# A change to a kernel

A Trainium2 kernel in Tile for eight cores. Each change is traced through the code before it is run; then its result is given, and at the end why.

## The inputs

From the reference program:

~~~python
D_MODEL = 1024
BATCH = 1
SEQ = 512
DEPTH = 1
ATTN_HEADS = 8
KV_HEADS = 2
HEAD_DIM = 64
Q_PER_KV = ATTN_HEADS // KV_HEADS
ATTN_WIDTH = ATTN_HEADS * HEAD_DIM
KV_WIDTH = KV_HEADS * HEAD_DIM
SSM_WIDTH = D_MODEL - ATTN_WIDTH
SSM_GROUP = 16
SSM_GROUPS = SSM_WIDTH // SSM_GROUP
SSM_STATE = 64
CMP_BLOCK = 32
CMP_STRIDE = 16
CMP_HIDDEN = 256
SEL_BLOCK = 64
SEL_TOPN = 16
WINDOW = 512
Q_BLOCK = 128
FORCE_SCORE = 1.0e4
ROPE_THETA = 10000.0
FFN_DIM = 2816
CONV_WIDTH = 3
NORM_EPS = 1e-6
IN_WIDTH = ATTN_WIDTH + 6 * KV_WIDTH + 3 * ATTN_HEADS + SSM_WIDTH
kernel_name = "hymba_nsa_s5_convffn_layer"
_first_inputs = setup_float32
_narrow_inputs = setup_float32
~~~

The reference program's inputs, by name, type and shape, before any split over the cores:

~~~text
x: bfloat16 [1, 512, 1024]
c: bfloat16 [1, 1024]
norm1_g: bfloat16 [1, 1024]
norm2_g: bfloat16 [1, 1024]
normf_g: bfloat16 [1024]
w_ada: bfloat16 [1, 1024, 6144]
b_ada: bfloat16 [1, 6144]
w_in: bfloat16 [1, 1024, 1816]
pe_k: bfloat16 [1, 32, 64]
pe_v: bfloat16 [1, 32, 64]
w_ck1: bfloat16 [1, 2048, 256]
w_ck2: bfloat16 [1, 256, 64]
w_cv1: bfloat16 [1, 2048, 256]
w_cv2: bfloat16 [1, 256, 64]
lam_re: bfloat16 [1, 32, 64]
lam_im: bfloat16 [1, 32, 64]
log_step: bfloat16 [1, 32]
b_re: bfloat16 [1, 32, 64, 16]
b_im: bfloat16 [1, 32, 64, 16]
c_re: bfloat16 [1, 32, 16, 64]
c_im: bfloat16 [1, 32, 16, 64]
d_skip: bfloat16 [1, 32, 16]
w_glu: bfloat16 [1, 512, 512]
b_glu: bfloat16 [1, 512]
attn_norm_g: bfloat16 [1, 512]
ssm_norm_g: bfloat16 [1, 512]
w_o: bfloat16 [1, 1024, 1024]
w_up: bfloat16 [1, 1024, 5632]
conv_w: bfloat16 [1, 3, 5632]
conv_b: bfloat16 [1, 5632]
w_down: bfloat16 [1, 2816, 1024]
~~~

## The kernel

This version passes the check below. Parts that the changes do not touch are left out, as marked.

~~~python
import math
import numpy as np
import ml_dtypes
import concourse.bass as bass
from concourse import mybir
from concourse.kernels.custom_comms.mesh import tile_mesh_allgather_device, tile_mesh_alltoall_device
BF = mybir.dt.bfloat16
F32 = mybir.dt.float32
HF = mybir.dt.float16
I32 = mybir.dt.int32
AF = mybir.ActivationFunctionType
ALU = mybir.AluOpType
AX = mybir.AxisListType
G8 = [list(range(8))]
EPS = 1e-6
NEG = -1.0e30
F = 2816
FS = 352
MULTS = list(range(9)) + list(range(7, -1, -1)) + [8 * (k + 1) for k in range(64)]
NM = len(MULTS)
MESH = ("core_a", "core_b", "hbm")
GC = 0.7978845608028654
def input_shard_spec():
    return {
        "lam_re": (None, MESH, None),
        "lam_im": (None, MESH, None),
        "log_step": (None, MESH),
        "b_re": (None, MESH, None, None),
        "b_im": (None, MESH, None, None),
        "c_re": (None, MESH, None, None),
        "c_im": (None, MESH, None, None),
        "d_skip": (None, MESH, None),
        "w_down": (None, MESH, None),
    }
def _const_a():
    ident = np.eye(128)
# ... lines 37 to 47 left out
    return np.concatenate([ident, rm, mask, cm.reshape(128, 128), np.tile(np.eye(64), (2, 2)), np.tile(rm[:64, :64], (2, 2))], 1)
def _const_b():
    half = 32
    inv = np.power(10000.0, -np.arange(half) * 2.0 / 64)
    ang = np.arange(512)[None, :] * inv[:, None]
    return np.concatenate([np.tile(np.cos(ang), (4, 1)), np.tile(np.sin(ang), (4, 1))], 1)
def kernel(tc, ins, outs):
    nc = tc.nc
    class Ordered:
        def __init__(self, eng):
            self.eng = eng
        def __getattr__(self, name):
            fn = getattr(self.eng, name)
            def call(*args, **kw):
                r = fn(*args, **kw)
                if hasattr(r, "ins"):
                    tc.keep_in_program_order(r)
                return r
            return call
    V = Ordered(nc.vector)
    A = Ordered(nc.scalar)
    T = Ordered(nc.tensor)
    G = Ordered(nc.gpsimd)
# ... lines 71 to 73 left out
    mu_d = nc.inline_tensor(np.tile(np.array(MULTS, np.float32), (128, 1)), name="const_m")
    with tc.sbuf_pool(name="sb", bufs=1) as sb, tc.sbuf_pool(name="wk", bufs=2) as wk, \
            tc.psum_pool(name="ps", bufs=6) as pp, tc.psum_pool(name="pq", bufs=2) as pq, nc.allow_non_contiguous_dma(reason="small vectors"), \
            nc.allow_low_precision(reason="16-bit operands"):
        def psum(name, dt=F32, pool=None):
            return (pool or pp).tile([128, 512 if dt is F32 else 1024], dt, name=name, tag="ps" if pool is None else "pq")
        pid = nc.sync.partition_id()
        kvj = pid // 4
        S = Ordered(nc.sync)
        def load(shape, src, name, eng=None, dt=BF, **kw):
            t = sb.tile(shape, dt, name=name, **kw)
            (eng or S).dma_start(out=t[:], in_=src)
            return t
        A.preload_act_table(AF.Exp)
        ca = load([128, 768], ca_d[:], "ca", A)
        ident, rm, maskd, cmask = ca[:, 0:128], ca[:, 128:256], ca[:, 256:384], ca[:, 384:512]
# ... lines 90 to 94 left out
        xt = sb.tile([128, 4, 1024], BF, name="xt", tag="t8b")
# ... lines 96 to 98 left out
        r1 = sb.tile([72, 128], BF, name="r1")
        S.dma_start(out=r1[0:8, :], in_=ins["norm1_g"][0].rearrange("(a b) -> a b", b=128))
        S.dma_start(out=r1[8:56, :], in_=ins["b_ada"][0].rearrange("(a b) -> a b", b=128))
        r2 = sb.tile([64, 128], BF, name="r2")
        Bt = sb.tile([128, 2, 2, 16], BF, name="Bt")
        lsr = sb.tile([2, 2], BF, name="lsr")
        dsk = sb.tile([128, 1], BF, name="dsk")
        G.dma_start(out=lsr[:], in_=ins["log_step"][0].rearrange("(a b) -> a b", b=2))
        lam4 = sb.tile([4, 128], BF, name="lam4")
# ... lines 108 to 117 left out
        epsc = sb.tile([128, 1], F32, name="epsc")
        V.memset(epsc[:], EPS)
        ones = sb.tile([128, 128], BF, name="ones")
        V.memset(ones[:], 1.0)
        bpad = sb.tile([128, 2, 2, 240], BF, name="bpad")
        V.memset(bpad[:], 0.0)
        se = sb.tile([128, 4, 240], BF, name="se")
        st = sb.tile([128, 8, 112], BF, name="st")
        V.memset(se[64:128], 0.0)
        V.memset(st[:], 0.0)
        Sp = sb.tile([128, 2, 2, 64], BF, name="Sp")
        V.memset(Sp[:], 0.0)
        r3 = sb.tile([8, 384], BF, name="r3")
        V.memset(r3[:], 0.0)
        vsb = sb.tile([128, 4, 2, 65], BF, name="vsb")
        V.memset(vsb[:, :, :, 64:65], 1.0)
        vcm = sb.tile([31, 65], HF, name="vcm")
        V.memset(vcm[:, 64:65], 1.0)
        dmy = sb.tile([128, 8], F32, name="dmy")
        ident16 = sb.tile([128, 128], HF, name="ident16")
        def rsq(out, in_, scale, nm):
            A.activation(out, in_, AF.Abs_reciprocal_sqrt, scale=scale, bias=epsc[0:out.shape[0], 0:1])
        def tr_rows(src, nrow, name):
            p_ = psum("p" + name, BF)
            T.transpose(p_[:, 0:nrow], src, ident[0:nrow, 0:nrow])
            t = sb.tile([128, nrow], F32, name=name)
            A.copy(t[:], p_[:, 0:nrow])
            return t
        cs = sb.tile([128, 8], HF, name="cs")
        ce = sb.tile([128, 8], F32, name="ce")
# ... lines 148 to 154 left out
        def ada(w, ncol, name):
            p_ = psum("pa" + name)
            for i in range(ncol):
                for k in range(8):
                    T.matmul(p_[:, i:i + 1], lhsT=w[:, k, 128 * i:128 * i + 128], rhs=cs[:, k:k + 1],
                             start=(k == 0), stop=(k == 7))
            mine = sb.tile([128, ncol], F32, name="mine" + name)
            V.tensor_copy(mine[:], p_[:, 0:ncol])
            return mine
        def ag(mine, ncol, name):
            every = sb.tile([128, 8, ncol], F32, name="every" + name)
            tile_mesh_allgather_device(tc, every[:], mine[:], "R p f -> S p R f", replica_groups=G8)
            return every
        wm = psum("wm", pool=pq)
        def warm(n, ap, w=None):
            for i in range(n):
                T.matmul((w or wm)[:], lhsT=ap[:, 0:128], rhs=ap, start=True, stop=True)
        lsw = sb.tile([2, 128], BF, name="lsw")
        step = sb.tile([128, 2], F32, name="step")
        lam = sb.tile([128, 4], F32, name="lam")
        lr, li = lam[:, 0:2], lam[:, 2:4]
        mlth = sb.tile([128, 2, 2], F32, name="mlth")
        mag = sb.tile([128, 2, 17], F32, name="mag")
        ang = sb.tile([128, 2, 2, NM], F32, name="ang")
        rnd = sb.tile([128, 2 * 2 * NM], F32, name="rnd")
        angf = ang[:].rearrange("p a b c -> p (a b c)")
        MAGIC = 12582912.0
        ss = sb.tile([128, 2, 4], F32, name="ss")
        xsq = sb.tile([128, 1024], BF, name="xsq")
        win = sb.tile([128, 8, 516], BF, name="win")
        def xstat(m):
            A.activation(xsq[:, 0:512], xt[:, m, 0:512], AF.Square, accum_out=ss[:, 0, m:m + 1])
            V.scalar_tensor_tensor(xsq[:, 512:1024], xt[:, m, 512:1024], 1.0, xt[:, m, 512:1024], op0=ALU.mult, op1=ALU.mult,
                                   accum_out=ss[:, 1, m:m + 1])
# ... lines 189 to 195 left out
        def ldwin(lst):
            for off, src, n in lst:
                S.dma_start(out=win[:, :, off:off + n], in_=wv[:, :, bass.ds(src, n)])
# ... lines 199 to 203 left out
        r4 = sb.tile([32, 128], BF, name="r4")
        S.dma_start(out=r4[:, 0:64], in_=ins["pe_k"][0])
        S.dma_start(out=r4[:, 64:128], in_=ins["pe_v"][0])
        w1c = sb.tile([128, 32, 256], BF, name="w1c", tag="t16")
        S.dma_start(out=w1c[0:64], in_=ins["w_ck1"][0].rearrange("(i d) h -> d i h", d=64))
        S.dma_start(out=w1c[64:128], in_=ins["w_cv1"][0].rearrange("(i d) h -> d i h", d=64))
        wck2 = load([128, 2, 64], ins["w_ck2"][0].rearrange("(a p) d -> p a d", p=128), "wck2")
        wcv2 = load([128, 2, 64], ins["w_cv2"][0].rearrange("(a p) d -> p a d", p=128), "wcv2")
        wa2 = load([128, 8, 512], wav[:, :, bass.ds(pid * 512 + 2048, 512)], "wa2")
        S.dma_start(out=r1[56:64, :], in_=ins["norm2_g"][0].rearrange("(a b) -> a b", b=128))
        S.dma_start(out=r1[64:72, :], in_=ins["normf_g"].rearrange("(a b) -> a b", b=128))
        wg = load([128, 4, 512], ins["w_glu"][0].rearrange("(p g) n -> p g n", g=4), "wg")
        mixv = sb.tile([128, 3, 4], BF, name="mixv")
        S.dma_start(out=mixv[:, 0], in_=ins["attn_norm_g"][0].rearrange("(p g) -> p g", g=4))
        S.dma_start(out=mixv[:, 1], in_=ins["ssm_norm_g"][0].rearrange("(p g) -> p g", g=4))
        S.dma_start(out=mixv[:, 2], in_=ins["b_glu"][0].rearrange("(p g) -> p g", g=4))
        xo = load([64, 1024], ins["x"][0][bass.ds(pid * 64, 64), :], "xo")
        wos = load([128, 4, 1024], ins["w_o"][0][512:1024].rearrange("(p g) n -> p g n", g=4), "wos")
        woa = sb.tile([128, 4, 1024], BF, name="woa")
        wdn = sb.tile([128, 3, 1024], BF, name="wdn")
        wup = sb.tile([128, 8, 2 * FS], BF, name="wup")
# ... lines 225 to 245 left out
        rr = sb.tile([128, 4], F32, name="rr")
# ... lines 247 to 251 left out
        dr = sb.tile([128, 4, 128], HF, name="dr")
# ... lines 253 to 255 left out
        n1g, bada = c1[:, 0:8], c1[:, 8:56]
        A.activation(angf, angf, AF.Sin, scale=6.283184)
        mod1 = sb.tile([128, 16], F32, name="mod1")
        V.tensor_add(mod1[:], ev1[:].rearrange("p a b -> p (a b)"), bada[:, 0:16])
        sh1 = mod1[:, 0:8]
        G1 = sb.tile([128, 8], F32, name="G1")
        V.scalar_tensor_tensor(G1[:], mod1[:, 8:16], 1.0, n1g, op0=ALU.add, op1=ALU.mult)
        hT = sb.tile([128, 8, 512], HF, name="hT", tag="t8a")
        pA = psum("pA", pool=pq)
        def zk(p, i, k):
            T.matmul(p[:], lhsT=win[:, k, i * 128:i * 128 + 128], rhs=hT[:, k], start=(k == 0), stop=(k == 7))
        def hx(dt):
            p_ = psum("pxt")
            for m in range(4):
                T.matmul(p_[:, m * 128:m * 128 + 128], lhsT=xt[:, m, dt * 128:dt * 128 + 128], rhs=dr[:, m], start=True, stop=True)
            if dt % 2 == 0:
                V.tensor_scalar(hT[:, dt], p_[:], G1[:, dt:dt + 1], sh1[:, dt:dt + 1], op0=ALU.mult, op1=ALU.add)
            else:
                A.activation(hT[:, dt], p_[:], AF.Identity, scale=G1[:, dt:dt + 1], bias=sh1[:, dt:dt + 1])
# ... lines 275 to 279 left out
        dsf = sb.tile([128, 1], F32, name="dsf")
        V.tensor_copy(dsf[64:128], dsk[64:128])
        dsd = sb.tile([128, 64], BF, name="dsd")
# ... lines 283 to 285 left out
        E = G
        sn, co = ang[:, 0], ang[:, 1]
        Pre = sb.tile([128, 2, 17], F32, name="Pre")
        Pim = sb.tile([128, 2, 17], F32, name="Pim")
        E.tensor_mul(Pre[:], mag[:], co[:, :, 0:17])
        E.tensor_mul(Pim[:], mag[:], sn[:, :, 0:17])
        def small(name, shape=(128, 2)):
            return sb.tile(list(shape), F32, name=name)
# ... lines 294 to 307 left out
        def b3(ap, n):
            return ap.unsqueeze(2).to_broadcast([128, 2, n])
        Bre, Bim = Bt[:, 0], Bt[:, 1]
        bb = sb.tile([128, 2, 2, 16], F32, name="bb")
        tb = sb.tile([128, 2, 16], F32, name="tb")
        tb2 = sb.tile([128, 2, 16], F32, name="tb2")
# ... lines 314 to 320 left out
        def outer(eng, o, ar, ai, br, bi, n, kind, nm):
            x0 = wk.tile([128, 2, n, 16], F32, name="x0" + nm, tag="ox0")
            x1 = wk.tile([128, 2, n, 16], F32, name="x1" + nm, tag="ox1")
            def pb(ap):
                return ap.unsqueeze(3).to_broadcast([128, 2, n, 16])
            def cbc(ap):
                return ap.unsqueeze(2).to_broadcast([128, 2, n, 16])
# ... lines 328 to 337 left out
        Vm = sb.tile([128, 2, 2, 144], BF, name="Vm")
        Wt = sb.tile([128, 2, 2, 128], BF, name="Wt")
        outer(E, Wt[:, 0].rearrange("p a b -> p (a b)"), Pre[:, :, 9:17], Pim[:, :, 9:17], bb[:, 0], bb[:, 1], 8, "re", "c")
        outer(V, Wt[:, 1].rearrange("p a b -> p (a b)"), Pre[:, :, 9:17], Pim[:, :, 9:17], bb[:, 0], bb[:, 1], 8, "im", "d")
        zA = sb.tile([64, 512], HF, name="zA")
        uT = sb.tile([128, 512], BF, name="uT")
        zB = sb.tile([128, 512], HF, name="zB")
        zC = sb.tile([64, 512], HF, name="zC")
        C2 = sb.tile([128, 512], HF, name="C2")
        qr = sb.tile([128, 512], HF, name="qr")
        kr = sb.tile([128, 512], HF, name="kr")
        def rope_mul(z, n, nm):
            a_ = wk.tile([128, 512], HF, name="ra" + nm, tag="ra")
            b_ = wk.tile([128, 512], HF, name="rb" + nm, tag="rb")
            V.tensor_mul(b_[0:n], z[:], sinT[0:n])
            V.tensor_mul(a_[0:n], z[:], cosT[0:n])
            return a_, b_
        def rope_mm(ab, n, w0, w1, dst, m, nm):
            p_ = psum("prot" + nm)
            T.matmul(p_[0:m], lhsT=w1, rhs=ab[1][0:n], start=True, stop=False)
            T.matmul(p_[0:m], lhsT=w0, rhs=ab[0][0:n], start=False, stop=True)
            A.copy(dst, p_[0:m])
# ... lines 360 to 372 left out
        U = sb.tile([128, 4, 64], BF, name="U")
        V.tensor_copy(U[:].rearrange("p a b -> p (a b)"), pU[:, 0:256])
        rope_mm(abq, 64, eye2[0:64], rot2[0:64], qr[:], 128, "q")
        p_ = psum("pwt", BF)
# ... lines 377 to 379 left out
        Ws = sb.tile([128, 2, 2, 128], BF, name="Ws")
# ... lines 381 to 387 left out
        p_ = psum("ppe", BF)
        T.transpose(p_[:, 0:32], r4[:], ident[0:32, 0:32])
        peT = sb.tile([128, 32], HF, name="peT")
# ... lines 391 to 399 left out
        outer(V, Vm[:, 1].rearrange("p a b -> p (a b)"), Pre[:, :, 0:9], Pim[:, :, 0:9], Cre, Cim, 9, "nim", "b")
        rope_mm(abk, 128, ident, rm, kr[:], 128, "k")
        In = sb.tile([128, 2, 2, 64], F32, name="In")
        V.tensor_copy(In[:].rearrange("p a b c -> p (a b c)"), pI[:, 0:256])
        ck, sk = co[:, :, 17:81], sn[:, :, 17:81]
        za = sb.tile([128, 2, 2, 64], F32, name="za")
        zt = sb.tile([128, 2, 64], F32, name="zt")
        zt2 = sb.tile([128, 2, 64], F32, name="zt2")
# ... lines 408 to 413 left out
        zs = sb.tile([128, 2, 2, 64], F32, name="zs")
        for ri in range(2):
            for gp in range(2):
                V.tensor_tensor_scan(zs[:, ri, gp], mag[:, gp, 8:9].to_broadcast([128, 64]), za[:, ri, gp], 0.0, op0=ALU.mult, op1=ALU.add)
        V.tensor_mul(za[:, 0], zs[:, 0], ck)
        V.tensor_mul(zt[:], zs[:, 1], sk)
        V.tensor_sub(Sp[:, 0, :, 1:64], za[:, 0, :, 0:63], zt[:, :, 0:63])
        G.tensor_mul(za[:, 1], zs[:, 1], ck)
        G.tensor_mul(zt2[:], zs[:, 0], sk)
        G.tensor_add(Sp[:, 1, :, 1:64], za[:, 1, :, 0:63], zt2[:, :, 0:63])
        toep = sb.tile([128, 4, 128], BF, name="toep")
        pTs = [psum("pT0"), psum("pT1")]
        for g in range(4):
            gp, g2 = g // 2, g % 2
            h = slice(64 * g2, 64 * g2 + 64)
            for tau in range(8):
                for ri in range(2):
                    T.matmul(pTs[g2][:, gp * 128 + 16 * tau:gp * 128 + 128], lhsT=bpad[h, ri, gp, 112 - 16 * tau:240 - 16 * tau],
                             rhs=Vm[h, ri, gp, 0:128 - 16 * tau], start=(tau == 0 and ri == 0), stop=(tau == 7 and ri == 1),
                             skip_group_check=True)
        for g2 in range(2):
            A.copy(toep[:, g2:4:2], pTs[g2][:, 0:256].rearrange("p (a b) -> p a b", a=2))
        f01 = sb.tile([128, 2, 512], HF, name="f01")
        for e in range(2):
            V.tensor_tensor(out=f01[:, e].rearrange("p (n i) -> p n i", i=16), in0=C2[:].rearrange("p (n i) -> p n i", i=16),
                            in1=peT[:, 16 * e:16 * e + 16].unsqueeze(1).to_broadcast([128, 32, 16]), op=ALU.add)
        gat = sb.tile([128, 4, 3], F32, name="gat")
        for m in range(4):
            p_ = psum("pD")
            for k in range(8):
                T.matmul(p_[:, 0:131], lhsT=hT[:, k, m * 128:m * 128 + 128], rhs=win[:, k, 384:515], start=(k == 0), stop=(k == 7))
            A.copy(vsb[:, m, :, 0:64], p_[:, 0:128].rearrange("p (a b) -> p a b", a=2))
            V.tensor_scalar(gat[:, m], p_[:, 128:131], -1.0, 80.0, op0=ALU.mult, op1=ALU.min)
        mine2 = ada(wa2, 4, "2")
        ev2 = ag(mine2, 4, "2")
        pYs = [psum("pY0"), psum("pY1")]
        for g in range(4):
            gp, g2 = g // 2, g % 2
            h = slice(64 * g2, 64 * g2 + 64)
            o_ = pYs[g2][:, gp * 64:gp * 64 + 64]
            T.matmul(o_, lhsT=toep[:, g], rhs=U[:, g], start=True, stop=False)
            T.matmul(o_, lhsT=Vm[h, 0, gp, 16:144], rhs=Sp[h, 0, gp], start=False, stop=False)
            T.matmul(o_, lhsT=Vm[h, 1, gp, 16:144], rhs=Sp[h, 1, gp], start=False, stop=True)
        Yc = sb.tile([128, 4, 64], BF, name="Yc")
        for g2 in range(2):
            A.copy(Yc[:, g2:4:2], pYs[g2][:, 0:128].rearrange("p (a b) -> p a b", a=2))
        A.activation(dmy[:, 5:6], Yc[:, 0, 0:1], AF.Gelu_apprx_tanh)
        nmx = sb.tile([128, 2, 4], F32, name="nmx")
        dgn = sb.tile([128, 2, 512], BF, name="dgn")
        def smax(m):
            n = (m + 1) * 128
            ps2 = []
            for b in range(2):
                p_ = psum("pS")
                h = slice(64 * b, 64 * b + 64)
                T.matmul(p_[:, 0:n], lhsT=qr[h, m * 128:n], rhs=kr[h, 0:n], start=True, stop=False, skip_group_check=True)
                ps2.append(p_)
            for b in range(2):
                p_ = ps2[b]
                T.matmul(p_[:, m * 128:n], lhsT=ident, rhs=maskd, start=False, stop=True, skip_group_check=True)
            for b in range(2):
                V.tensor_reduce(nmx[:, b, m:m + 1], ps2[b][:, 0:n], axis=AX.X, op=ALU.max, negate=True)
            V.tensor_scalar(dgn[:, 0, m * 128:n], ident, nmx[:, 0, m:m + 1], None, op0=ALU.mult)
            A.activation(dgn[:, 1, m * 128:n], ident, AF.Copy, scale=nmx[:, 1, m:m + 1])
        smax(3)
        smax(2)
        pG = psum("pG")
        T.matmul(pG[64:128, :], lhsT=dsd[64:128], rhs=uT[64:128], start=True, stop=False, skip_group_check=True)
        for tau in range(8):
            for g in range(4):
                T.matmul(pG[64:128, tau:512:8], lhsT=st[:, tau, 48 - 16 * g:112 - 16 * g], rhs=Yc[:, g],
                         start=False, stop=(tau == 7 and g == 3), skip_group_check=True)
        ysend = sb.tile([128, 8, 64], BF, name="ysend")
        A.activation(ysend[64:128].rearrange("p a b -> p (a b)"), pG[64:128], AF.Gelu_apprx_tanh)
        yR = sb.tile([128, 4, 64], BF, name="yR")
        tile_mesh_alltoall_device(tc, yR[:], ysend[64:128], "R (c g) S F -> S (R c) g F", {"g": 4}, replica_groups=G8)
        V.tensor_copy(woa[64:65, 0, 0:1], ysend[64:65, 0, 0:1])
        S.dma_start(out=woa[:], in_=ins["w_o"][0][0:512].rearrange("(p g) n -> p g n", g=4))
        for av in range(2):
            S.dma_start(out=r3[4 * av:4 * av + 3, 0:FS], in_=ins["conv_w"][0][:, bass.ds(pid * FS + av * F, FS)])
            S.dma_start(out=r3[4 * av + 3:4 * av + 4, 0:FS], in_=ins["conv_b"][:, bass.ds(pid * FS + av * F, FS)])
        S.dma_start(out=wdn[:, 0:2], in_=ins["w_down"][0][0:256].rearrange("(a p) d -> p a d", p=128))
        S.dma_start(out=wdn[0:96, 2], in_=ins["w_down"][0][256:352])
        wuv = ins["w_up"][0].rearrange("(k p) n -> p k n", p=128)
        S.dma_start(out=wup[:, :, 0:FS], in_=wuv[:, :, bass.ds(pid * FS, FS)])
        S.dma_start(out=wup[:, :, FS:2 * FS], in_=wuv[:, :, bass.ds(pid * FS + F, FS)])
        smax(1)
        smax(0)
        pkv = [psum("pk", pool=pq), psum("pv", pool=pq)]
        for hh in range(2):
            for i in range(32):
                for p_, s in ((pkv[0], slice(0, 64)), (pkv[1], slice(64, 128))):
                    T.matmul(p_[:, hh * 32:hh * 32 + 31], lhsT=w1c[s, i, hh * 128:hh * 128 + 128],
                             rhs=f01[s, i // 16, i:i + 16 * 30 + 1:16], start=(i == 0), stop=(i == 31))
        hg = sb.tile([128, 2, 2, 31], HF, name="hg")
        for e in range(2):
            A.activation(hg[:, e], pkv[e][:, 0:64].rearrange("p (a b) -> p a b", a=2)[:, :, 0:31], AF.Gelu_apprx_tanh)
        A.activation(dmy[:, 4:5], hg[:, 0, 0, 0:1], AF.Exp, scale=0.0)
        p_ = psum("pck")
        p2_ = psum("pcv")
        for hh in range(2):
            T.matmul(p_[0:64, 0:31], lhsT=wck2[:, hh], rhs=hg[:, 0, hh], start=(hh == 0), stop=(hh == 1))
            T.matmul(p2_[0:31, 0:64], lhsT=hg[:, 1, hh], rhs=wcv2[:, hh], start=(hh == 0), stop=(hh == 1))
        kcT = sb.tile([64, 31], HF, name="kcT")
        V.tensor_copy(kcT[:], p_[0:64, 0:31])
        V.tensor_copy(vcm[:, 0:64], p2_[0:31, 0:64])
        A.activation(gat[:], gat[:], AF.Exp)
        def bc(ap, n=8):
            return ap.unsqueeze(2).to_broadcast([128, n, 64])
        def tb8(ap, n=8):
            return ap.unsqueeze(1).to_broadcast([128, n, 64])
        def v8(p, n=8):
            return p[:, 0:64 * n].rearrange("p (a b) -> p a b", a=n)
        def sqrtn(in_, scale, nm):
            t_ = sb.tile([128, 64], F32, name="sqn" + nm)
            A.activation(t_[:], in_, AF.Abs_reciprocal_sqrt, scale=scale, bias=epsc[:, 0:1])
            return t_
        p_ = psum("pxo", BF)
        for dt in range(8):
            T.transpose(p_[:, dt * 64:dt * 64 + 64], xo[:, dt * 128:dt * 128 + 128], ident[0:64, 0:64])
        xoT = sb.tile([128, 8, 64], F32, name="xoT")
        c5 = tr_rows(r1[:], 72, "c5")
        n2g, nfg = c5[:, 56:64], c5[:, 64:72]
        A.copy(xoT[:].rearrange("p a b -> p (a b)"), p_[:, 0:512])
        pc = psum("pc")
        T.matmul(pc[:, 0:128], lhsT=ident, rhs=cmask, start=True, stop=False, skip_group_check=True)
        for m in range(4):
            T.matmul(pc[:, m * 32:m * 32 + 31], lhsT=qr[0:64, m * 128:m * 128 + 128], rhs=kcT[:], start=False, stop=(m == 3), skip_group_check=True)
        pcv = pc[:, 0:128].rearrange("p (a b) -> p a b", a=4)[:, :, 0:31]
        nmc = sb.tile([128, 4], F32, name="nmc")
        V.tensor_reduce(nmc[:], pcv, axis=AX.X, op=ALU.max, negate=True)
        V.tensor_scalar(nmc[:], nmc[:], 1.0e29, None, op0=ALU.min)
        dgc = sb.tile([128, 512], BF, name="dgc")
        for m in range(4):
            V.tensor_scalar(dgc[:, m * 128:m * 128 + 128], ident, nmc[:, m:m + 1], None, op0=ALU.mult)
        V.tensor_scalar(gat[:], gat[:], 1.0, None, op0=ALU.add)
        V.reciprocal(gat[:], gat[:])
        pgl = psum("pgl")
        for g in range(4):
            for k in range(4):
                T.matmul(pgl[:, g * 64:g * 64 + 64], lhsT=wg[:, k, g:512:4], rhs=yR[:, k], start=(k == 0), stop=(k == 3))
        bglu = sb.tile([128, 4], F32, name="bglu")
        V.tensor_copy(bglu[:], mixv[:, 2])
        mixs = sb.tile([128, 4], BF, name="mixs")
        V.tensor_scalar(mixs[:], mixv[:, 1], 0.5, None, op0=ALU.mult)
        gl = sb.tile([128, 4, 64], F32, name="gl")
        V.tensor_tensor(out=gl[:], in0=v8(pgl, 4), in1=bc(bglu[:], 4), op=ALU.add)
        A.activation(gl[:], gl[:], AF.Tanh, scale=0.5)
        mod2 = sb.tile([128, 32], F32, name="mod2")
        V.tensor_add(mod2[:], ev2[:].rearrange("p a b -> p (a b)"), bada[:, 16:48])
        gt1, sh2, gt2 = mod2[:, 0:8], mod2[:, 8:16], mod2[:, 24:32]
        G2 = sb.tile([128, 8], F32, name="G2")
        V.scalar_tensor_tensor(G2[:], mod2[:, 16:24], 1.0, n2g, op0=ALU.add, op1=ALU.mult)
        PT = sb.tile([128, 2, 4, 512], BF, name="PT")
        def expT(kt):
            n = 512 - kt * 128
            ks = slice(kt * 128, kt * 128 + 128)
            ps2 = []
            for b in range(2):
                p_ = psum("pST")
                h = slice(64 * b, 64 * b + 64)
                T.matmul(p_[:, 0:n], lhsT=kr[h, ks], rhs=qr[h, kt * 128:512], start=True, stop=False, skip_group_check=True)
                ps2.append(p_)
            for b in range(2):
                p_ = ps2[b]
                T.matmul(p_[:, 0:128], lhsT=maskd, rhs=ident, start=False, stop=False, skip_group_check=True)
                T.matmul(p_[:, 0:n], lhsT=ones[:], rhs=dgn[:, b, kt * 128:512], start=False, stop=True, skip_group_check=True)
                A.activation(PT[:, b, kt, kt * 128:512], p_[:, 0:n], AF.Exp)
        expT(3)
        expT(2)
        expT(1)
        yg = sb.tile([128, 4, 64], BF, name="yg")
        V.scalar_tensor_tensor(yg[:], gl[:], 1.0, yR[:], op0=ALU.add, op1=ALU.mult)
        sq = sb.tile([128, 4, 64], BF, name="sq")
        A.activation(sq[:], yg[:], AF.Square)
        ygm = sb.tile([128, 4, 64], BF, name="ygm")
        V.tensor_tensor(out=ygm[:], in0=yg[:], in1=bc(mixs[:], 4), op=ALU.mult)
        expT(0)
        pct = psum("pct")
# ... lines 593 to 596 left out
        PcT = sb.tile([31, 512], BF, name="PcT")
        A.activation(PcT[:], pct[0:31, :], AF.Exp)
        sm = sb.tile([128, 3, 4], F32, name="sm")
        cf = sb.tile([128, 3, 4], F32, name="cf")
        tb_ = sb.tile([128, 3, 4, 64], HF, name="tb_")
# ... lines 602 to 609 left out
        for b in range(2):
            V.tensor_scalar(sm[:, b], pos[b][:, :, 64], 1e-30, None, op0=ALU.max)
        V.reciprocal(cf[:, 0:2], sm[:, 0:2])
        for b in range(2):
            V.tensor_mul(cf[:, b], cf[:, b], gat[:, :, 1 + b])
        for b in range(2):
            V.tensor_tensor(out=tb_[:, b], in0=pos[b][:, :, 0:64], in1=cf[:, b].unsqueeze(2).to_broadcast([128, 4, 64]), op=ALU.mult)
        po = psum("poc")
        pos.append(po[:, 0:260].rearrange("p (a b) -> p a b", a=4))
        for m in range(4):
            T.matmul(po[:, m * 65:m * 65 + 65], lhsT=PcT[:, m * 128:m * 128 + 128], rhs=vcm[:], start=True, stop=True)
        V.tensor_scalar(sm[:, 2], pos[2][:, :, 64], 1e-30, None, op0=ALU.max)
        V.tensor_add(tb_[:, 0], tb_[:, 0], tb_[:, 1])
        V.reciprocal(cf[:, 2], sm[:, 2])
        V.tensor_mul(cf[:, 2], cf[:, 2], gat[:, :, 0])
        V.tensor_tensor(out=tb_[:, 2], in0=pos[2][:, :, 0:64], in1=cf[:, 2].unsqueeze(2).to_broadcast([128, 4, 64]), op=ALU.mult)
        pss = psum("pss")
        for r in range(4):
            T.matmul(pss[:, 0:64], lhsT=ones[:], rhs=sq[:, r], start=(r == 0), stop=(r == 3))
        sqs = sqrtn(pss[:, 0:64], 1.0 / (512 * 4), "s")
        ps_s = psum("pso_s")
        for M in range(8):
            for r in range(4):
                T.matmul(ps_s[:, M * 64:M * 64 + 64], lhsT=wos[:, r, M * 128:M * 128 + 128], rhs=ygm[:, r], start=(r == 0), stop=(r == 3))
        warm(4, wos[:, 0, 0:512], psum("wm1"))
        osum = sb.tile([128, 4, 64], BF, name="osum")
        V.tensor_add(osum[:], tb_[:, 0], tb_[:, 2])
        pot = psum("pot", BF)
        for m in range(4):
            T.transpose(pot[0:64, m * 128:m * 128 + 128], osum[:, m], ident)
        osend = sb.tile([64, 8, 64], BF, name="osend")
        V.tensor_copy(osend[:].rearrange("p a b -> p (a b)"), pot[0:64, 0:512])
        oR = sb.tile([128, 4, 64], BF, name="oR")
        tile_mesh_alltoall_device(tc, oR[:], osend[:], "R (c g) S F -> S (R c) g F", {"g": 4}, replica_groups=G8)
        warm(6, wos[:, 0, 0:512], psum("wm2"))
        wsx = sb.tile([128, 8, 64], F32, name="wsx")
        V.tensor_tensor(out=wsx[:], in0=bc(gt1), in1=tb8(sqs[:]), op=ALU.mult)
        xs = sb.tile([128, 8, 64], F32, name="xs")
        V.tensor_tensor(out=xs[:], in0=v8(ps_s), in1=wsx[:], op=ALU.mult)
        oRm = sb.tile([128, 4, 64], BF, name="oRm")
        V.tensor_tensor(out=oRm[:], in0=oR[:], in1=bc(mixv[:, 0], 4), op=ALU.mult)
        V.tensor_add(xs[:], xs[:], xoT[:])
        sqa = sb.tile([128, 4, 64], BF, name="sqa")
        A.activation(sqa[:], oR[:], AF.Square)
        psa = psum("psa")
        ps_a = [psum("pso_a", pool=pq) for q in range(2)]
        def woam(q, M):
            for r in range(4):
                T.matmul(ps_a[q][:, M * 64:M * 64 + 64], lhsT=woa[:, r, (4 * q + M) * 128:(4 * q + M) * 128 + 128], rhs=oRm[:, r], start=(r == 0), stop=(r == 3))
        for r in range(4):
            T.matmul(psa[:, 0:64], lhsT=ones[:], rhs=sqa[:, r], start=(r == 0), stop=(r == 3))
        for M in range(8):
            woam(M // 4, M % 4)
        sqa_ = sqrtn(psa[:, 0:64], 1.0 / 512, "a")
        wax = sb.tile([128, 8, 64], F32, name="wax")
        x1 = sb.tile([128, 8, 64], F32, name="x1")
        x1h = sb.tile([128, 8, 64], HF, name="x1h")
        sq2 = sb.tile([128, 8, 64], BF, name="sq2")
        xg = sb.tile([128, 8, 64], F32, name="xg")
        pn2 = psum("pn2")
        V.tensor_tensor(out=wax[:], in0=bc(gt1), in1=tb8(sqa_[:]), op=ALU.mult)
        for q in range(2):
            qs = slice(4 * q, 4 * q + 4)
            V.tensor_tensor(out=x1[:, qs], in0=v8(ps_a[q], 4), in1=wax[:, qs], op=ALU.mult)
            V.tensor_add(x1[:, qs], x1[:, qs], xs[:, qs])
            A.activation(sq2[:, qs], x1[:, qs], AF.Square)
            for M in range(4 * q, 4 * q + 4):
                T.matmul(pn2[:, 0:64], lhsT=ones[:], rhs=sq2[:, M], start=(M == 0), stop=(M == 7))
        V.tensor_tensor(out=xg[:], in0=x1[:], in1=bc(G2[:]), op=ALU.mult)
        sq2_ = sqrtn(pn2[:, 0:64], 1.0 / 1024, "2")
        A.activation(dmy[:, 2:3], sq2_[:, 0:1], AF.Silu)
        H2all = sb.tile([128, 2, 8, 4, 64], HF, name="H2all", tag="t8c")
        H2s = [H2all[:, q] for q in range(2)]
        for q in range(2):
            qs = slice(4 * q, 4 * q + 4)
            h2 = sb.tile([128, 4, 64], HF, name="h2%d" % q)
            V.tensor_tensor(out=xg[:, qs], in0=xg[:, qs], in1=tb8(sq2_[:], 4), op=ALU.mult)
            V.tensor_tensor(out=h2[:], in0=xg[:, qs], in1=bc(sh2[:, qs], 4), op=ALU.add)
            tile_mesh_allgather_device(tc, H2s[q].rearrange("p a b c -> p a (b c)"), h2[:].rearrange("p a b -> p (a b)"), "R p f -> S p R f", replica_groups=G8, stream="q%d" % q)
        V.tensor_copy(x1h[:], x1[:])
        pc3 = psum("pc3", BF)
        c3 = sb.tile([128, 3, 8], F32, name="c3")
        for ft in range(3):
            T.transpose(pc3[:, ft * 8:ft * 8 + 8], r3[:, ft * 128:ft * 128 + 128], ident[0:8, 0:8])
        A.copy(c3[:].rearrange("p a b -> p (a b)"), pc3[:, 0:24])
        warm(6, wup[:, 0, 0:512], psum("wm3", pool=pq))
        act = sb.tile([128, 3, 512], BF, name="act")
        sz = (128, 128, 96)
        pus = {}
        def up(ft, av, q):
            n = sz[ft]
            if q == 0:
                pus[ft, av] = psum("pup")
            for k in range(4):
                T.matmul(pus[ft, av][0:n], lhsT=wup[:, 4 * q + k, av * FS + ft * 128:av * FS + ft * 128 + n], rhs=H2s[q][:, :, k, :],
                         start=(q == 0 and k == 0), stop=(q == 1 and k == 3))
        def conv(ft):
            n = sz[ft]
            cv = []
            col = [[c3[0:n, ft, 4 * av + t:4 * av + t + 1] for t in range(4)] for av in range(2)]
            for av in range(2):
                cv.append(wk.tile([128, 512], BF, name="cv%d" % av, tag="cv%d" % av))
                A.activation(cv[av][0:n], pus[ft, av][0:n], AF.Identity, scale=col[av][2], bias=col[av][3])
                if av == 0:
                    c1_ = wk.tile([128, 512], BF, name="cw", tag="cw")
                    A.activation(c1_[0:n], pus[ft, 0][0:n], AF.Copy, scale=col[0][1])
            V.scalar_tensor_tensor(cv[0][0:n, 2:512], pus[ft, 0][0:n, 0:510], col[0][0], cv[0][0:n, 2:512], op0=ALU.mult, op1=ALU.add)
            V.tensor_add(cv[0][0:n, 1:512], cv[0][0:n, 1:512], c1_[0:n, 0:511])
            A.activation(cv[0][0:n], cv[0][0:n], AF.Silu)
# ... lines 719 to 721 left out
        for ft in range(3):
# ... lines 723 to 727 left out
        partall = sb.tile([128, 2, 8, 4, 64], BF, name="partall", tag="t8b")
        rcall = sb.tile([128, 2, 8, 256], BF, name="rcall", tag="t8a")
        rcs = [rcall[:, q] for q in range(2)]
        pds = {}
        def down(d, ft, pool=None):
            n = sz[ft]
            if ft == 0:
                pds[d] = psum("pdn", pool=pool)
            T.matmul(pds[d][:], lhsT=wdn[0:n, ft, d * 128:d * 128 + 128], rhs=act[0:n, ft], start=(ft == 0), stop=(ft == 2))
        def evac(d):
            o_ = partall[:, d // 4, :, d % 4, :]
            if d % 2:
                V.tensor_scalar(o_, v8(pds[d]), gt2[:, d:d + 1], None, op0=ALU.mult)
            else:
                A.activation(o_, v8(pds[d]), AF.Copy, scale=gt2[:, d:d + 1])
# ... lines 743 to 749 left out
        for d in range(4, 6):
            down(d, 0)
            down(d, 1)
        warm(3, wdn[:, 0, 0:512], wm4)
        for d in range(4):
            down(d, 2)
# ... lines 756 to 759 left out
        for d in range(6, 8):
            for ft in range(3):
                down(d, ft)
        for d in range(4, 8):
            evac(d)
        for q in range(2):
            tile_mesh_alltoall_device(tc, rcs[q], partall[:, q].rearrange("p a b c -> p a (b c)"), replica_groups=G8, stream="q%d" % q)
        sq3 = sb.tile([128, 8, 64], BF, name="sq3")
        x2b = sb.tile([128, 8, 64], BF, name="x2b")
        pnf = psum("pnf", pool=pq)
        pfs = [psum("pf0", BF), psum("pf1", BF)]
        prs = [psum("pr") for q in range(2)]
        for q in range(2):
            qs = slice(4 * q, 4 * q + 4)
            T.matmul(prs[q][:, 0:256], lhsT=ident16, rhs=x1h[:, qs].rearrange("p a b -> p (a b)"), start=True, stop=False)
        for q in range(2):
            qs = slice(4 * q, 4 * q + 4)
            for r in range(8):
                T.matmul(prs[q][:, 0:256], lhsT=ident, rhs=rcs[q][:, r], start=False, stop=(r == 7))
            A.activation(sq3[:, qs], v8(prs[q], 4), AF.Square)
            V.tensor_tensor(out=x2b[:, qs], in0=v8(prs[q], 4), in1=bc(nfg[:, qs], 4), op=ALU.mult)
            for M in range(4 * q, 4 * q + 4):
                T.matmul(pnf[0:64, 0:1], lhsT=sq3[:, M], rhs=ones[:, 0:1], start=(M == 0), stop=(M == 7))
            for dt in range(4 * q, 4 * q + 4):
                T.transpose(pfs[q][0:64, (dt - 4 * q) * 128:(dt - 4 * q) * 128 + 128], x2b[:, dt], ident)
        rnf = sb.tile([64, 1], F32, name="rnf")
        rsq(rnf[:], pnf[0:64, 0:1], 1.0 / 1024, "f")
        fin = sb.tile([64, 2, 8, 512], BF, name="fin", tag="t16")
        ofs = []
        for q in range(2):
            of = sb.tile([64, 512], BF, name="of%d" % q)
            if q == 0:
                V.tensor_scalar(of[:], pfs[0][0:64, 0:512], rnf[:, 0:1], None, op0=ALU.mult)
            else:
                A.activation(of[:], pfs[1][0:64, 0:512], AF.Copy, scale=rnf[:, 0:1])
            ofs.append(of)
        for q in range(2):
            tile_mesh_allgather_device(tc, fin[:, q], ofs[q][:], "R p f -> S p R f", replica_groups=G8, stream="q%d" % q)
            (nc.sync if q == 0 else nc.scalar).dma_start(out=outs[0][0].rearrange("(r p) d -> p r d", p=64)[:, :, 512 * q:512 * q + 512], in_=fin[:, q])
~~~

## The check

Each version is built for the chip and then run in the instruction-level simulator with its race detector on. The run must end, and the outputs must be finite and agree with the reference within bounds. A version can fail by a data race, a semaphore race, a deadlock, NaN or inf, wrong values, a read of memory that it has not written, or a refusal by the build. The simulator fills memory that was never written with NaN and refuses most reads of bytes that still belong to an earlier tile. Tile gives a tile its slot at its first write; tiles of one tag take their slots in the order in which the code first writes them, while other ready work may be reordered; a deadlock over slots is found when the kernel is built.

## Change 1, to the kernel above

~~~diff
--- before.py
+++ after.py
@@ -421,6 +421,33 @@
         G.tensor_mul(za[:, 1], zs[:, 1], ck)
         G.tensor_mul(zt2[:], zs[:, 0], sk)
         G.tensor_add(Sp[:, 1, :, 1:64], za[:, 1, :, 0:63], zt2[:, :, 0:63])
+        nmx = sb.tile([128, 2, 4], F32, name="nmx")
+        dgn = sb.tile([128, 2, 512], BF, name="dgn")
+        pSm = {}
+        def smm(m):
+            n = (m + 1) * 128
+            for b in range(2):
+                p_ = psum("pS")
+                h = slice(64 * b, 64 * b + 64)
+                T.matmul(p_[:, 0:n], lhsT=qr[h, m * 128:n], rhs=kr[h, 0:n], start=True, stop=False, skip_group_check=True)
+                pSm[m, b] = p_
+            for b in range(2):
+                T.matmul(pSm[m, b][:, m * 128:n], lhsT=ident, rhs=maskd, start=False, stop=True, skip_group_check=True)
+        def smred(m):
+            n = (m + 1) * 128
+            for b in range(2):
+                V.tensor_reduce(nmx[:, b, m:m + 1], pSm[m, b][:, 0:n], axis=AX.X, op=ALU.max, negate=True)
+            V.tensor_scalar(dgn[:, 0, m * 128:n], ident, nmx[:, 0, m:m + 1], None, op0=ALU.mult)
+        def smdg(m):
+            A.activation(dgn[:, 1, m * 128:(m + 1) * 128], ident, AF.Copy, scale=nmx[:, 1, m:m + 1])
+        A.activation(dmy[:, 5:6], kr[:, 0:1], AF.Gelu_apprx_tanh)
+        smm(3)
+        smm(2)
+        for av in range(2):
+            S.dma_start(out=r3[4 * av:4 * av + 3, 0:FS], in_=ins["conv_w"][0][:, bass.ds(pid * FS + av * F, FS)])
+            S.dma_start(out=r3[4 * av + 3:4 * av + 4, 0:FS], in_=ins["conv_b"][:, bass.ds(pid * FS + av * F, FS)])
+        S.dma_start(out=wdn[:, 0:2], in_=ins["w_down"][0][0:256].rearrange("(a p) d -> p a d", p=128))
+        S.dma_start(out=wdn[0:96, 2], in_=ins["w_down"][0][256:352])
         toep = sb.tile([128, 4, 128], BF, name="toep")
         pTs = [psum("pT0"), psum("pT1")]
         for g in range(4):
@@ -433,20 +460,18 @@
                              skip_group_check=True)
         for g2 in range(2):
             A.copy(toep[:, g2:4:2], pTs[g2][:, 0:256].rearrange("p (a b) -> p a b", a=2))
+        gat = sb.tile([128, 4, 3], F32, name="gat")
+        for m in range(4):
+            p_ = psum("pD", pool=pq)
+            for k in range(8):
+                T.matmul(p_[:, 0:131], lhsT=hT[:, k, m * 128:m * 128 + 128], rhs=win[:, k, 384:515], start=(k == 0), stop=(k == 7))
+            A.copy(vsb[:, m, :, 0:64], p_[:, 0:128].rearrange("p (a b) -> p a b", a=2))
+            A.activation(gat[:, m], p_[:, 128:131], AF.Copy, scale=-1.0)
         f01 = sb.tile([128, 2, 512], HF, name="f01")
         for e in range(2):
             V.tensor_tensor(out=f01[:, e].rearrange("p (n i) -> p n i", i=16), in0=C2[:].rearrange("p (n i) -> p n i", i=16),
                             in1=peT[:, 16 * e:16 * e + 16].unsqueeze(1).to_broadcast([128, 32, 16]), op=ALU.add)
-        gat = sb.tile([128, 4, 3], F32, name="gat")
-        for m in range(4):
-            p_ = psum("pD")
-            for k in range(8):
-                T.matmul(p_[:, 0:131], lhsT=hT[:, k, m * 128:m * 128 + 128], rhs=win[:, k, 384:515], start=(k == 0), stop=(k == 7))
-            A.copy(vsb[:, m, :, 0:64], p_[:, 0:128].rearrange("p (a b) -> p a b", a=2))
-            V.tensor_scalar(gat[:, m], p_[:, 128:131], -1.0, 80.0, op0=ALU.mult, op1=ALU.min)
-        mine2 = ada(wa2, 4, "2")
-        ev2 = ag(mine2, 4, "2")
-        pYs = [psum("pY0"), psum("pY1")]
+        pYs = [psum("pY0", pool=pq), psum("pY1", pool=pq)]
         for g in range(4):
             gp, g2 = g // 2, g % 2
             h = slice(64 * g2, 64 * g2 + 64)
@@ -457,48 +482,32 @@
         Yc = sb.tile([128, 4, 64], BF, name="Yc")
         for g2 in range(2):
             A.copy(Yc[:, g2:4:2], pYs[g2][:, 0:128].rearrange("p (a b) -> p a b", a=2))
-        A.activation(dmy[:, 5:6], Yc[:, 0, 0:1], AF.Gelu_apprx_tanh)
-        nmx = sb.tile([128, 2, 4], F32, name="nmx")
-        dgn = sb.tile([128, 2, 512], BF, name="dgn")
-        def smax(m):
-            n = (m + 1) * 128
-            ps2 = []
-            for b in range(2):
-                p_ = psum("pS")
-                h = slice(64 * b, 64 * b + 64)
-                T.matmul(p_[:, 0:n], lhsT=qr[h, m * 128:n], rhs=kr[h, 0:n], start=True, stop=False, skip_group_check=True)
-                ps2.append(p_)
-            for b in range(2):
-                p_ = ps2[b]
-                T.matmul(p_[:, m * 128:n], lhsT=ident, rhs=maskd, start=False, stop=True, skip_group_check=True)
-            for b in range(2):
-                V.tensor_reduce(nmx[:, b, m:m + 1], ps2[b][:, 0:n], axis=AX.X, op=ALU.max, negate=True)
-            V.tensor_scalar(dgn[:, 0, m * 128:n], ident, nmx[:, 0, m:m + 1], None, op0=ALU.mult)
-            A.activation(dgn[:, 1, m * 128:n], ident, AF.Copy, scale=nmx[:, 1, m:m + 1])
-        smax(3)
-        smax(2)
+        smred(3)
+        smdg(3)
         pG = psum("pG")
         T.matmul(pG[64:128, :], lhsT=dsd[64:128], rhs=uT[64:128], start=True, stop=False, skip_group_check=True)
         for tau in range(8):
             for g in range(4):
                 T.matmul(pG[64:128, tau:512:8], lhsT=st[:, tau, 48 - 16 * g:112 - 16 * g], rhs=Yc[:, g],
                          start=False, stop=(tau == 7 and g == 3), skip_group_check=True)
+        smred(2)
         ysend = sb.tile([128, 8, 64], BF, name="ysend")
         A.activation(ysend[64:128].rearrange("p a b -> p (a b)"), pG[64:128], AF.Gelu_apprx_tanh)
         yR = sb.tile([128, 4, 64], BF, name="yR")
         tile_mesh_alltoall_device(tc, yR[:], ysend[64:128], "R (c g) S F -> S (R c) g F", {"g": 4}, replica_groups=G8)
         V.tensor_copy(woa[64:65, 0, 0:1], ysend[64:65, 0, 0:1])
         S.dma_start(out=woa[:], in_=ins["w_o"][0][0:512].rearrange("(p g) n -> p g n", g=4))
-        for av in range(2):
-            S.dma_start(out=r3[4 * av:4 * av + 3, 0:FS], in_=ins["conv_w"][0][:, bass.ds(pid * FS + av * F, FS)])
-            S.dma_start(out=r3[4 * av + 3:4 * av + 4, 0:FS], in_=ins["conv_b"][:, bass.ds(pid * FS + av * F, FS)])
-        S.dma_start(out=wdn[:, 0:2], in_=ins["w_down"][0][0:256].rearrange("(a p) d -> p a d", p=128))
-        S.dma_start(out=wdn[0:96, 2], in_=ins["w_down"][0][256:352])
         wuv = ins["w_up"][0].rearrange("(k p) n -> p k n", p=128)
         S.dma_start(out=wup[:, :, 0:FS], in_=wuv[:, :, bass.ds(pid * FS, FS)])
         S.dma_start(out=wup[:, :, FS:2 * FS], in_=wuv[:, :, bass.ds(pid * FS + F, FS)])
-        smax(1)
-        smax(0)
+        smdg(2)
+        smm(1)
+        smm(0)
+        smred(1)
+        smred(0)
+        smdg(1)
+        smdg(0)
+        V.tensor_scalar(gat[:], gat[:], 80.0, None, op0=ALU.min)
         pkv = [psum("pk", pool=pq), psum("pv", pool=pq)]
         for hh in range(2):
             for i in range(32):
@@ -509,15 +518,8 @@
         for e in range(2):
             A.activation(hg[:, e], pkv[e][:, 0:64].rearrange("p (a b) -> p a b", a=2)[:, :, 0:31], AF.Gelu_apprx_tanh)
         A.activation(dmy[:, 4:5], hg[:, 0, 0, 0:1], AF.Exp, scale=0.0)
-        p_ = psum("pck")
-        p2_ = psum("pcv")
-        for hh in range(2):
-            T.matmul(p_[0:64, 0:31], lhsT=wck2[:, hh], rhs=hg[:, 0, hh], start=(hh == 0), stop=(hh == 1))
-            T.matmul(p2_[0:31, 0:64], lhsT=hg[:, 1, hh], rhs=wcv2[:, hh], start=(hh == 0), stop=(hh == 1))
-        kcT = sb.tile([64, 31], HF, name="kcT")
-        V.tensor_copy(kcT[:], p_[0:64, 0:31])
-        V.tensor_copy(vcm[:, 0:64], p2_[0:31, 0:64])
-        A.activation(gat[:], gat[:], AF.Exp)
+        mine2 = ada(wa2, 4, "2")
+        ev2 = ag(mine2, 4, "2")
         def bc(ap, n=8):
             return ap.unsqueeze(2).to_broadcast([128, n, 64])
         def tb8(ap, n=8):
@@ -535,6 +537,15 @@
         c5 = tr_rows(r1[:], 72, "c5")
         n2g, nfg = c5[:, 56:64], c5[:, 64:72]
         A.copy(xoT[:].rearrange("p a b -> p (a b)"), p_[:, 0:512])
+        p_ = psum("pck")
+        p2_ = psum("pcv")
+        for hh in range(2):
+            T.matmul(p_[0:64, 0:31], lhsT=wck2[:, hh], rhs=hg[:, 0, hh], start=(hh == 0), stop=(hh == 1))
+            T.matmul(p2_[0:31, 0:64], lhsT=hg[:, 1, hh], rhs=wcv2[:, hh], start=(hh == 0), stop=(hh == 1))
+        kcT = sb.tile([64, 31], HF, name="kcT")
+        V.tensor_copy(kcT[:], p_[0:64, 0:31])
+        V.tensor_copy(vcm[:, 0:64], p2_[0:31, 0:64])
+        A.activation(gat[:], gat[:], AF.Exp)
         pc = psum("pc")
         T.matmul(pc[:, 0:128], lhsT=ident, rhs=cmask, start=True, stop=False, skip_group_check=True)
         for m in range(4):
@@ -559,11 +570,6 @@
         gl = sb.tile([128, 4, 64], F32, name="gl")
         V.tensor_tensor(out=gl[:], in0=v8(pgl, 4), in1=bc(bglu[:], 4), op=ALU.add)
         A.activation(gl[:], gl[:], AF.Tanh, scale=0.5)
-        mod2 = sb.tile([128, 32], F32, name="mod2")
-        V.tensor_add(mod2[:], ev2[:].rearrange("p a b -> p (a b)"), bada[:, 16:48])
-        gt1, sh2, gt2 = mod2[:, 0:8], mod2[:, 8:16], mod2[:, 24:32]
-        G2 = sb.tile([128, 8], F32, name="G2")
-        V.scalar_tensor_tensor(G2[:], mod2[:, 16:24], 1.0, n2g, op0=ALU.add, op1=ALU.mult)
         PT = sb.tile([128, 2, 4, 512], BF, name="PT")
         def expT(kt):
             n = 512 - kt * 128
@@ -632,23 +638,34 @@
             for r in range(4):
                 T.matmul(ps_s[:, M * 64:M * 64 + 64], lhsT=wos[:, r, M * 128:M * 128 + 128], rhs=ygm[:, r], start=(r == 0), stop=(r == 3))
         warm(4, wos[:, 0, 0:512], psum("wm1"))
+        mod2 = sb.tile([128, 32], F32, name="mod2")
+        V.tensor_add(mod2[:], ev2[:].rearrange("p a b -> p (a b)"), bada[:, 16:48])
+        gt1, sh2, gt2 = mod2[:, 0:8], mod2[:, 8:16], mod2[:, 24:32]
+        G2 = sb.tile([128, 8], F32, name="G2")
+        V.scalar_tensor_tensor(G2[:], mod2[:, 16:24], 1.0, n2g, op0=ALU.add, op1=ALU.mult)
         osum = sb.tile([128, 4, 64], BF, name="osum")
         V.tensor_add(osum[:], tb_[:, 0], tb_[:, 2])
         pot = psum("pot", BF)
         for m in range(4):
             T.transpose(pot[0:64, m * 128:m * 128 + 128], osum[:, m], ident)
+        wsx = sb.tile([128, 8, 64], F32, name="wsx")
+        V.tensor_tensor(out=wsx[:], in0=bc(gt1), in1=tb8(sqs[:]), op=ALU.mult)
         osend = sb.tile([64, 8, 64], BF, name="osend")
         V.tensor_copy(osend[:].rearrange("p a b -> p (a b)"), pot[0:64, 0:512])
         oR = sb.tile([128, 4, 64], BF, name="oR")
         tile_mesh_alltoall_device(tc, oR[:], osend[:], "R (c g) S F -> S (R c) g F", {"g": 4}, replica_groups=G8)
+        pc3 = psum("pc3", BF)
+        c3 = sb.tile([128, 3, 8], F32, name="c3")
+        for ft in range(3):
+            T.transpose(pc3[:, ft * 8:ft * 8 + 8], r3[:, ft * 128:ft * 128 + 128], ident[0:8, 0:8])
+        A.copy(c3[:].rearrange("p a b -> p (a b)"), pc3[:, 0:24])
         warm(6, wos[:, 0, 0:512], psum("wm2"))
-        wsx = sb.tile([128, 8, 64], F32, name="wsx")
-        V.tensor_tensor(out=wsx[:], in0=bc(gt1), in1=tb8(sqs[:]), op=ALU.mult)
-        xs = sb.tile([128, 8, 64], F32, name="xs")
-        V.tensor_tensor(out=xs[:], in0=v8(ps_s), in1=wsx[:], op=ALU.mult)
+        xs0 = sb.tile([128, 8, 64], F32, name="xs0")
+        xs = sb.tile([128, 8, 64], HF, name="xs")
+        V.tensor_tensor(out=xs0[:], in0=v8(ps_s), in1=wsx[:], op=ALU.mult)
         oRm = sb.tile([128, 4, 64], BF, name="oRm")
         V.tensor_tensor(out=oRm[:], in0=oR[:], in1=bc(mixv[:, 0], 4), op=ALU.mult)
-        V.tensor_add(xs[:], xs[:], xoT[:])
+        V.tensor_add(xs[:], xs0[:], xoT[:])
         sqa = sb.tile([128, 4, 64], BF, name="sqa")
         A.activation(sqa[:], oR[:], AF.Square)
         psa = psum("psa")
@@ -662,20 +679,26 @@
             woam(M // 4, M % 4)
         sqa_ = sqrtn(psa[:, 0:64], 1.0 / 512, "a")
         wax = sb.tile([128, 8, 64], F32, name="wax")
-        x1 = sb.tile([128, 8, 64], F32, name="x1")
+        x1t = sb.tile([128, 8, 64], HF, name="x1t")
         x1h = sb.tile([128, 8, 64], HF, name="x1h")
         sq2 = sb.tile([128, 8, 64], BF, name="sq2")
         xg = sb.tile([128, 8, 64], F32, name="xg")
         pn2 = psum("pn2")
+        wm3 = psum("wm3")
+        warm(4, wup[:, 0, 0:512], wm3)
         V.tensor_tensor(out=wax[:], in0=bc(gt1), in1=tb8(sqa_[:]), op=ALU.mult)
         for q in range(2):
             qs = slice(4 * q, 4 * q + 4)
-            V.tensor_tensor(out=x1[:, qs], in0=v8(ps_a[q], 4), in1=wax[:, qs], op=ALU.mult)
-            V.tensor_add(x1[:, qs], x1[:, qs], xs[:, qs])
-            A.activation(sq2[:, qs], x1[:, qs], AF.Square)
+            V.tensor_tensor(out=x1t[:, qs], in0=v8(ps_a[q], 4), in1=wax[:, qs], op=ALU.mult)
+        for q in range(2):
+            qs = slice(4 * q, 4 * q + 4)
+            V.tensor_add(x1h[:, qs], x1t[:, qs], xs[:, qs])
+            A.activation(sq2[:, qs], x1h[:, qs], AF.Square)
             for M in range(4 * q, 4 * q + 4):
                 T.matmul(pn2[:, 0:64], lhsT=ones[:], rhs=sq2[:, M], start=(M == 0), stop=(M == 7))
-        V.tensor_tensor(out=xg[:], in0=x1[:], in1=bc(G2[:]), op=ALU.mult)
+            if q == 0:
+                warm(1, wup[:, 0, 0:512], wm3)
+        V.tensor_tensor(out=xg[:], in0=x1h[:], in1=bc(G2[:]), op=ALU.mult)
         sq2_ = sqrtn(pn2[:, 0:64], 1.0 / 1024, "2")
         A.activation(dmy[:, 2:3], sq2_[:, 0:1], AF.Silu)
         H2all = sb.tile([128, 2, 8, 4, 64], HF, name="H2all", tag="t8c")
@@ -686,13 +709,7 @@
             V.tensor_tensor(out=xg[:, qs], in0=xg[:, qs], in1=tb8(sq2_[:], 4), op=ALU.mult)
             V.tensor_tensor(out=h2[:], in0=xg[:, qs], in1=bc(sh2[:, qs], 4), op=ALU.add)
             tile_mesh_allgather_device(tc, H2s[q].rearrange("p a b c -> p a (b c)"), h2[:].rearrange("p a b -> p (a b)"), "R p f -> S p R f", replica_groups=G8, stream="q%d" % q)
-        V.tensor_copy(x1h[:], x1[:])
-        pc3 = psum("pc3", BF)
-        c3 = sb.tile([128, 3, 8], F32, name="c3")
-        for ft in range(3):
-            T.transpose(pc3[:, ft * 8:ft * 8 + 8], r3[:, ft * 128:ft * 128 + 128], ident[0:8, 0:8])
-        A.copy(c3[:].rearrange("p a b -> p (a b)"), pc3[:, 0:24])
-        warm(6, wup[:, 0, 0:512], psum("wm3", pool=pq))
+        warm(12, wup[:, 0, 0:512], wm3)
         act = sb.tile([128, 3, 512], BF, name="act")
         sz = (128, 128, 96)
         pus = {}
@@ -772,16 +789,27 @@
         for q in range(2):
             qs = slice(4 * q, 4 * q + 4)
             T.matmul(prs[q][:, 0:256], lhsT=ident16, rhs=x1h[:, qs].rearrange("p a b -> p (a b)"), start=True, stop=False)
-        for q in range(2):
-            qs = slice(4 * q, 4 * q + 4)
+        def prmm(q):
             for r in range(8):
                 T.matmul(prs[q][:, 0:256], lhsT=ident, rhs=rcs[q][:, r], start=False, stop=(r == 7))
+        def fsq(q):
+            qs = slice(4 * q, 4 * q + 4)
             A.activation(sq3[:, qs], v8(prs[q], 4), AF.Square)
             V.tensor_tensor(out=x2b[:, qs], in0=v8(prs[q], 4), in1=bc(nfg[:, qs], 4), op=ALU.mult)
+        def fnm(q):
             for M in range(4 * q, 4 * q + 4):
                 T.matmul(pnf[0:64, 0:1], lhsT=sq3[:, M], rhs=ones[:, 0:1], start=(M == 0), stop=(M == 7))
-            for dt in range(4 * q, 4 * q + 4):
-                T.transpose(pfs[q][0:64, (dt - 4 * q) * 128:(dt - 4 * q) * 128 + 128], x2b[:, dt], ident)
+        def ftr(q):
+            for dt in range(4):
+                T.transpose(pfs[q][0:64, dt * 128:dt * 128 + 128], x2b[:, 4 * q + dt], ident)
+        prmm(0)
+        fsq(0)
+        prmm(1)
+        fsq(1)
+        fnm(0)
+        ftr(0)
+        fnm(1)
+        ftr(1)
         rnf = sb.tile([64, 1], F32, name="rnf")
         rsq(rnf[:], pnf[0:64, 0:1], 1.0 / 1024, "f")
         fin = sb.tile([64, 2, 8, 512], BF, name="fin", tag="t16")
~~~

### Trace

1. Hunks in order.
 - New block before `toep`: `nmx`, `dgn`, `smm`/`smred`/`smdg`, a Gelu on `dmy[:, 5:6]` reading `kr`, `smm(3)`, `smm(2)`; `r3` and `wdn` loads moved up on the sync queue.
 - `pD` and `pY0/pY1` move to the two-slot `pq` tag; `gat` is evacuated by ScalarE, with `min` later on VectorE; `f01` goes after it.
 - `smax` is split around `pG`; `smm(1)`, `smm(0)` follow.
 - `ada(wa2)` and its allgather move after `hg`; `pck/pcv`, `kcT`, `vcm` and the `gat` Exp move after `xoT`.
 - `mod2`/`G2` move after `wm1`; `wsx` moves up; `pc3`/`c3` move before `wm2`; `xs0` is new, `xs` becomes fp16.
 - `x1` becomes `x1t` plus `x1h`; `wm3` moves to tag `ps`.
 - The tail is split into `prmm`, `fsq`, `fnm`, `ftr`.

2. Does the early score block find its inputs? `qr` is written by `rope_mm(abq, ...)` and `kr` by `rope_mm(abk, ...)`, both printed above the insertion. `smm(3)` has n=512: `qr[h, 384:512]` against `kr[h, 0:512]` fills one 2 KiB bank, then the mask adds into columns 384:512. `smm(2)` fills 0:384 and masks 256:384; `smm(0)` fills and masks 0:128. Each `tensor_reduce` reads exactly 0:n, so no unwritten PSUM column is read.

3. Can the six `ps` slots lock? First writes run pS(3,0), pS(3,1), pS(2,0), pS(2,1), pT0, pT1: all six. Next is `pG`, needing any one of the six slots free again. The reader of pS(3,0) is `smred(3)` on VectorE, written before `pG`. VectorE work ahead of it is the scan chain, `Sp` and `f01`, none of which needs `pG`. `smred(3)` also needs no ScalarE result beyond those already made.

4. The following tiles are pS(1,0), pS(1,1), pS(0,0), pS(0,1). They take slots freed by `smred(3)`, `smred(2)` and the `toep` copies. `smred(2)` stands before the `ysend` activation and waits only on `smm(2)`. `smdg(2)` on ScalarE waits on `smred(2)`. No VectorE instruction before `smred(2)` waits on `smm(1)`, so the chain runs one way. The next `ps` tiles, pa2, pxo, pc5, pck, pcv, pc, each wait on readers already written above them.

5. Does `pq` lock with two slots? Sequence: pD for m=0,1,2,3, then pY0, pY1, then pk, pv. pD(2) needs pD(0) released by its two ScalarE reads, both written before pD(2). pY0 needs pD(2), pY1 needs pD(3), pk needs the `Yc` copy of pY0. TensorE computes the `pY` pair only after the pD evacuations, and `toep` is copied by ScalarE before them. `wm` and `pA` are earlier tiles of this tag, and no printed warm after this point uses the default `wm`. Closed.

6. Is `gat` the same? Before: min(-x, 80) in one instruction. Now ScalarE Copy with scale -1.0 reads `p_[:, 128:131]`, VectorE takes the min with 80.0 in place, and the Exp comes after. Then add 1 and reciprocal. The clamp still precedes Exp, so no overflow. Each of the four m writes 3 columns before the full read.

7. Which removed block carried a wait? `p_` is rebound often: `p_ = psum("pxo", BF)` is transposed, `tr_rows` uses its own local `p_`, `A.copy(xoT..., p_[:, 0:512])` reads it, and only then does `p_ = psum("pck")` rebind. `kcT` is written before the `pc` loop reads it; `vcm[:, 0:64]` is written well before `poc`.

8. Moved loads: `V.memset(r3[:], 0.0)` stands far above the new `r3` DMAs, so columns 352:384 are zero and the partial rows overwrite after it. `pc3` transposes 3 by 128 columns of `r3` after the loads. `wdn` is its own untagged tile, read only by `down` and late warms. Semaphores for these edges are Tile's.

9. Collective order becomes a2a(yR), allgather(ev2), a2a(oR), where the allgather previously came first. All cores run the same code, so they agree on the order. `mine2` is written before its allgather. Does anything before that allgather wait on `ev2`? Its first reader is `mod2`, now after `wm1`, so no cycle. `yR` and `ev2` are separate tiles. The callee's body is not printed and the Trainium skill does not say how it signals; no printed line shares a buffer between the two.

10. `gt1`, `sh2`, `gt2`, `G2` are now bound after `wm1`. First readers: `wsx` (after), `h2`, `xg`, `evac`. No printed use falls in the gap between the old and new places. `sqs`, read by the moved `wsx`, is computed before `ps_s`. `n2g` exists since `c5`.

11. PSUM from `pss` onward: pss, ps_s, wm1, pot, pc3, wm2, then psa, pn2, wm3. pss is released by the `sqrtn` read; ps_s by `xs0`, its read, written earlier on VectorE; wm1, never read, by its matmuls. wm3 stays live until `warm(12)`, on TensorE before the first `up`. Six `pup` banks then find pn2 read by `sq2_` and wm3 finished. `pq` now goes from ps_a directly to later tiles; ps_a is read by the `x1t` pair.

12. Accumulation: the single warm between the two halves of `pn2` writes bank wm3. The PSUM page of the Trainium skill says a first matmul clears bits only in its own bank and quadrants; two live tiles have separate banks, so `pn2` keeps its sum. In the tail `fnm(0)` and `fnm(1)` write `pnf` with `ftr(0)` between, in bank pf0, which likewise leaves `pnf` alone. `prs[1]` starts before `prmm(0)`, in its own bank.

13. Values: `x1h` in fp16 already fed the final residual; now it also feeds `sq2` and `xg`, with `xs` and `x1t` rounded to fp16 first. With 10 fraction bits against bf16 operands around it, the error stays small; the low-precision allowance covers the pool block. `x1` has no printed reader left. Space: xs 2 KiB and x1 2 KiB become xs0 2, xs 1, x1t 1, no growth. All operands start at partition 0, and GpSimd gets no PSUM operand.

14. Weighing: no fault follows. The riskiest access is the `pG` write into a reused slot; the `toep` copies and `smred(3)`, written before it and free of later TensorE work, close it. The unprinted collective body under the new order is the remaining doubt. The forecast is a clean run with agreeing outputs.

Verdict before the run: it passes the check (chance of passing: 83 in 100).

### Result

The version passed the check.

## Why change 1 passed

A near version read memory that it had not written, or went out of bounds:

~~~text
concourse.bass_interp.WorkerFailure: Worker process crashed during simulation: 1 (exit code 1), 2 (exit code 1), 3 (exit code 1), 4 (exit code 1), 5 (exit code 1), 6 (exit code 1), 7 (exit code 1), 8 (exit code 1)
Worker 1 raised RuntimeError: Attempt to read data for sbuf tensor xs_1202 (id: 144) accessed memory that's uninitialized
(The other workers' errors are in this exception's `raised`, and on stderr.)
~~~

From that version to this one (the hunks that bear on the fault; 2 others are left out):

~~~diff
--- before.py
+++ after.py
@@ -666,5 +666,5 @@
         oRm = sb.tile([128, 4, 64], BF, name="oRm")
         V.tensor_tensor(out=oRm[:], in0=oR[:], in1=bc(mixv[:, 0], 4), op=ALU.mult)
-        V.tensor_add(xs[:], xs[:], xoT[:])
+        V.tensor_add(xs[:], xs0[:], xoT[:])
         sqa = sb.tile([128, 4, 64], BF, name="sqa")
         A.activation(sqa[:], oR[:], AF.Square)
~~~

The result holds because every read of a renamed residual buffer has its writer under the same name. The change splits one fp32 buffer into two: `V.tensor_tensor(out=xs0[:], in0=v8(ps_s), in1=wsx[:], op=ALU.mult)` writes the product to `xs0`, and `xs` is now a new fp16 tile that nothing writes before the add. The add reads the right source: `V.tensor_add(xs[:], xs0[:], xoT[:])`.

The near version kept `V.tensor_add(xs[:], xs[:], xoT[:])`. There its first operand is the fresh fp16 `xs`, and the message names exactly that tensor: "sbuf tensor xs_1202 (id: 144) accessed memory that's uninitialized". The message gives no instruction; that add is the reader, since it is the first printed read of `xs`, no line before it writes `xs`, and the differing line changes only this operand. In the kernel before the change the same in-place add was sound, because `V.tensor_tensor(out=xs[:], in0=v8(ps_s), ...)` had just filled `xs`.

The same rename elsewhere in the diff is complete: `x1t[:, qs]` is written for both halves before `V.tensor_add(x1h[:, qs], x1t[:, qs], xs[:, qs])`, and `sq2`, `xg` and the tail matmul all read `x1h`. The deciding rule, no read of unwritten bytes, comes from the check and the message.

On a chip. No chip run of this version is shown, and a pass in the simulator leaves that open.

The trace in hindsight. The forecast was right. The deciding place is the rename of `xs`, which step 13 passed over with sizes and rounding: it never quotes the add that must read `xs0`, nor sets a writer against each read. Step 11 mentions `xs0` only as the reader of `ps_s`. So the main risk was left unexamined, while step 14 called the `pG` slot the riskiest access.

Step 11 is false in its order "psa, pn2, wm3": a slot is given at the first write, and `warm(4, wup[:, 0, 0:512], wm3)` is written before the first `pn2` matmul. `wm3` and `pn2` both take slots released by earlier work, so no lock follows. Step 13's "All operands start at partition 0" is false for the change as a whole: for b = 1 `smm` reads `qr` and `kr` from partition 64. Step 9 rested on the unprinted collective body; the pass settles that doubt for the simulator only.

To carry over. When a change splits an in-place buffer into a source and a new destination of another dtype, check each later read of the old name for a writer of the new tile, and quote that line.
